# Two dual-stream transformer layers, then two latent and dilated attention layers

A Trainium2 kernel in Tile, and a series of changes to it. Each change is traced through the code, then its result is given.

Weights arrive in pieces through `self.dma`, and `piece` hands `dense`, `out_proj` and the feed-forward loops a `hi` and a `lo` half, which are multiplied as three products into a PSUM bank. ScalarE and VectorE empty the banks into SBUF tiles of the tags `A8`, `S4` and `S2`, whose slots are taken at the first write. Most transposes are not issued at once: they are appended to the list `self.later` and run by `pop` or `flush`, which `dense` calls between pieces and `attention` calls after each `front`. `weave` interleaves a main generator with a side generator at a fixed rate. The framework derives semaphores from the order in which the Python code emits reads and writes, so a queued closure counts only from the place where it is popped.

## The inputs

The reference program's inputs, by name, type and shape:

~~~text
x: float32 [1, 256, 1024]
c: float32 [1, 1024]
ctx: float32 [1, 256, 1024]
c_ctx: float32 [1024]
w_mod: float32 [2, 1024, 6144]
b_mod: float32 [2, 6144]
norm1_g: float32 [2, 1024]
w_in: float32 [2, 1024, 2304]
q_norm_g: float32 [2, 64]
k_norm_g: float32 [2, 64]
lambda_q1: float32 [2, 64]
lambda_k1: float32 [2, 64]
lambda_q2: float32 [2, 64]
lambda_k2: float32 [2, 64]
subln_g: float32 [2, 128]
pool_w: float32 [2, 4, 64, 64]
pool_scale: float32 [2, 256]
conv_dw_w: float32 [2, 31, 256]
conv_dw_b: float32 [2, 256]
conv_ln_g: float32 [2, 256]
conv_ln_b: float32 [2, 256]
w_out: float32 [2, 1024, 1024]
norm2_g: float32 [2, 1024]
w_ffn_in: float32 [2, 1024, 5632]
w_ffn_out: float32 [2, 2816, 1024]
positions_2: int32 [1, 256]
rel_bias_2: float32 [32, 8]
attn_norm_2: float32 [2, 1024]
w_in_2: float32 [2, 1024, 2208]
g_cq_2: float32 [2, 384]
g_ckv_2: float32 [2, 256]
w_uq_2: float32 [2, 384, 768]
w_ukv_2: float32 [2, 256, 1024]
g_mla_q_2: float32 [2, 96]
g_mla_k_2: float32 [2, 96]
g_dil_q_2: float32 [2, 64]
g_dil_k_2: float32 [2, 64]
w_out_2: float32 [2, 1024, 1024]
ffn_norm_2: float32 [2, 1024]
w_up_2: float32 [2, 1024, 5632]
conv_w_2: float32 [2, 3, 5632]
conv_b_2: float32 [2, 5632]
w_down_2: float32 [2, 2816, 1024]
~~~

## The kernel

This version passes the check below. Parts that the changes do not touch are left out, as marked.

~~~python
import math
from contextlib import ExitStack, nullcontext
import numpy as np
import concourse.bass as bass
import concourse.tile as tile
from concourse import mybir
F32 = mybir.dt.float32
F32R = mybir.dt.float32r
BF16 = mybir.dt.bfloat16
I32 = mybir.dt.int32
AF = mybir.ActivationFunctionType
ALU = mybir.AluOpType
AX = mybir.AxisListType
PSUM = mybir.MemoryType.PSUM if hasattr(mybir, "MemoryType") else bass.MemoryType.PSUM
DRAM = bass.MemoryType.DRAM
P = 128
D = 1024
KD = D // P
SEQ = 256
DEPTH = 2
GRID_W = 64
H1, HD = 4, 64
FF = 2816
NF = FF // P
EPS = 1e-6
CONV_K = 31
CPAD = CONV_K // 2
MH, MQK, MNOPE, MROPE = 8, 96, 64, 32
QL, KVL = 384, 256
DH = 8
THETA = 10000.0
MAGIC = float(0x5F3759DF)
RND = float(1.5 * 2 ** 23)
NEG = -1.0e30
LAG = 2
TAPS = 1.4
C_ID, C_COS, C_SIN, C_INVF, C_SELC, C_SELB, NCONST = 0, 128, 256, 384, 400, 402, 402 + 256
def _bucket(rel):
    nb, n = 16, np.abs(rel)
    max_exact = nb // 2
    large = max_exact + (
        np.log(np.maximum(n, 1).astype(np.float32) / np.float32(max_exact)) / np.float32(math.log(1024 / max_exact))
        * np.float32(nb - max_exact)
    ).astype(np.int32)
    large = np.minimum(large, nb - 1)
    return (rel > 0).astype(np.int32) * nb + np.where(n < max_exact, n, large)
# ... lines 47 to 81 left out
class _Kernel:
    def __init__(self, ctx, tc, io, out):
# ... lines 84 to 87 left out
        pool = lambda name, bufs, **kw: ctx.enter_context(tc.tile_pool(name=name, bufs=bufs, **kw))
# ... lines 89 to 104 left out
    def nm(self, s):
        self.n += 1
        return f"{s}{self.n}"
    def A8(self, shape, dt=F32):
        return self.big.tile(shape, dt, tag="A8", name=self.nm("a8_"))
    def S4(self, shape, dt=F32):
        return self.s4.tile(shape, dt, tag="S4", name=self.nm("s4_"))
    def S2(self, shape, dt=F32):
        return self.s2.tile(shape, dt, tag="S2", name=self.nm("s2_"))
    def sm(self, n, dt=F32):
        assert n <= 32
        t = self.small.tile([P, 32], dt, tag="sm", name=self.nm("sm_"))
        return t[:, :n]
    def bank(self, pool="aux"):
        return getattr(self, pool).tile([P, 512], F32, tag=pool, name=self.nm(f"{pool}_"))
    def dma(self, dst, src):
        last = self.last
        with self.tc.issue_after(last) if last is not None else nullcontext():
            i = self.nc.sync.dma_start(dst, src)
        self.last = getattr(i, "ins", i)
    def mm(self, o, lhsT, rhs, start=True, stop=True):
        self.nc.tensor.matmul(o, lhsT, rhs, start=start, stop=stop)
    def rstd(self, ss, n, inv_d):
        g = self.nc.gpsimd
        v, y = self.sm(n), self.sm(n)
        g.tensor_scalar(v, ss, float(inv_d), EPS, op0=ALU.mult, op1=ALU.add)
        g.tensor_tensor(y, v, self.mhalf[:, :n], op=ALU.pow)
        return y
# ... lines 133 to 144 left out
    def pop(self, n=1):
        for _ in range(min(n, len(self.later))):
            self.later.pop(0)()
    def flush(self):
        self.pop(len(self.later))
    def load(self, view, a, b):
        n = a * b
        raw = self.wraw.tile([P, 1024], F32, tag="raw", name=self.nm("raw_"))
        self.dma(raw[:, :n].rearrange("p (a b) -> p a b", a=a), view)
        return raw
    def piece(self, view, a, b):
# ... lines 156 to 158 left out
        hl = self.whl.tile([P, 2, 1024], F32R, tag="hl", name=self.nm("hl_"))
# ... lines 160 to 164 left out
    def wview(self, w, k0, nk, c0, c1):
        return w[k0 * P:(k0 + nk) * P, c0:c1].rearrange("(k p) c -> p k c", p=P)
    def dense(self, stat, nk, w, c0, c1, toks, evac, splits=None, kpp=None, early=False):
        n = c1 - c0
        splits = splits or [(0, n)]
        kpp = kpp or max(1, 1024 // n)
        banks = {(t, j): self.bank("acc") for t in toks for j in range(len(splits))}
        for k0 in range(0, nk, kpp):
            kn = min(kpp, nk - k0)
            hi, lo = self.piece(self.wview(w, k0, kn, c0, c1), kn, n)
            for t in toks:
                for kk in range(kn):
                    k = k0 + kk
                    for j, (s0, s1) in enumerate(splits):
                        o = banks[t, j][:, :s1 - s0]
                        self.mm(o, stat(0, k, t), hi[:, kk, s0:s1], start=(k == 0), stop=False)
                        self.mm(o, stat(0, k, t), lo[:, kk, s0:s1], start=False, stop=False)
                        self.mm(o, stat(1, k, t), hi[:, kk, s0:s1], start=False, stop=(k == nk - 1))
                if early and k0 == 0:
                    self.flush()
                if k0 + kn == nk:
                    for j, (s0, s1) in enumerate(splits):
                        evac(t, j, banks[t, j][:, :s1 - s0])
            if k0 + kn < nk:
                self.pop(-(-len(self.later) * kpp // (nk - k0 - kn)))
            yield
    def transpose4(self, srcs, rows=P):
        b = self.bank()
        for j, s in enumerate(srcs):
            self.nc.tensor.transpose(b[:rows, j * P:(j + 1) * P], s, self.ident)
        return b[:rows, :len(srcs) * P].rearrange("p (j t) -> p j t", t=P)
    def setup(self):
        nc, io = self.nc, self.io
        km = self.cst.tile([P, NCONST], F32, tag="km", name="km")
# ... lines 199 to 208 left out
        self.mean_w = self.cst.tile([P, P], F32, tag="mean_w", name="mean_w")
        nc.gpsimd.memset(self.mean_w, 1.0 / 256.0)
        self.mean_c = self.mean_w[:, 0:1]
        self.ones = self.cst.tile([P, P], F32, tag="ones", name="ones")
        nc.gpsimd.memset(self.ones, 1.0)
        self.mhalf = self.cst.tile([P, 32], F32, tag="mhalf", name="mhalf")
# ... lines 215 to 222 left out
        self.cs = self.cst.tile([P, KD, 4], F32R, tag="cs", name="cs")
        self.csf = self.cst.tile([P, KD, 2], F32, tag="csf", name="csf")
# ... lines 225 to 228 left out
    def columns(self, items, tag):
        nc = self.nc
        n = max(r + ap.shape[0] for r, ap, _ in items)
        rows = self.setp.tile([n, P], F32, tag=f"rows{tag[:3]}", name=self.nm("rows"))
# ... lines 233 to 236 left out
        def turn():
            b = self.bank()
            nc.tensor.transpose(b[:, :n], rows, self.ident[:n, :n])
            cols = self.lay.tile([P, n], F32, tag=tag, name=self.nm(tag))
            nc.vector.tensor_copy(cols, b[:, :n])
            return cols
        return turn
    def ada_bias(self, l, part, dst):
        self.dma(dst, self.io["b_mod"][l:l + 1, part * D:(part + 1) * D].partition_broadcast(P))
# ... lines 246 to 296 left out
    def sums_to_cols(self, dst, bcol):
        for s, acc in self._accs.items():
            b = self.bank()
            for j in range(KD):
                self.mm(b[:, j:j + 1], acc[:, j * P:(j + 1) * P], self.ones[:, 0:1])
            self.nc.vector.tensor_add(dst[:, :, s], b[:, 0:KD], bcol)
    def rows_to_gates(self, gates):
        rows, _ = self._rows
        for n in range(2):
            for s, g in enumerate(gates):
                b = self.bank()
                self.mm(b, self.selb[s], rows[n])
                self.nc.vector.tensor_add(g[:, n * 512:(n + 1) * 512], g[:, n * 512:(n + 1) * 512], b)
    def sums_to_gates(self, gates):
        for s, acc in self._accs.items():
            for n in range(2):
                b = self.bank()
                self.mm(b, self.ones, acc[:, n * 512:(n + 1) * 512])
                self.nc.vector.tensor_add(
                    gates[s][:, n * 512:(n + 1) * 512], gates[s][:, n * 512:(n + 1) * 512], b)
    def gate(self, l, part, slot):
        g = self.gatep.tile([P, D], F32, tag=f"gate{slot}", name=self.nm("gate"), bufs=1)
        self.ada_bias(l, part, g)
        return g
    def mean_square(self, x, keep=False):
        ss, v, y = self.sm(2), self.sm(1), self.sm(1)
        if keep:
            y = self.lay.tile([P, 1], F32, tag=self.nm("rs"), name=self.nm("rs"))
        g = self.nc.gpsimd
        for h in range(2):
            junk = self.junkp.tile([P, 512], BF16, tag="junk", name=self.nm("jk"))
            self.nc.scalar.activation(
                junk, x[:, h * 512:(h + 1) * 512], AF.Square, scale=D ** -0.5, accum_out=ss[:, h:h + 1])
        g.tensor_scalar(v, ss[:, 0:1], ss[:, 1:2], EPS, op0=ALU.add, op1=ALU.add)
        g.tensor_tensor(y, v, self.mhalf[:, :1], op=ALU.pow)
        return y
    def parts(self, T):
        if T > 256:
            return [self.A8([P, 4, T], F32R) for _ in range(2)]
        t = self.A8([P, 2, 4, T], F32R)
        return [t[:, 0], t[:, 1]]
    def norm_out(self, T):
        if T <= 256:
            ts = [self.A8([P, 2, 4, T], F32R) for _ in range(2)]
            return [[t[:, 0], t[:, 1]] for t in ts]
        return [[self.A8([P, 4, T], F32R) for _ in range(2)] for _ in range(2)]
    def norm_front(self, x):
        xs, r = self.S4([P, D]), self.mean_square(x)
        for h in range(2):
            cs = slice(h * 512, (h + 1) * 512)
            self.nc.vector.tensor_scalar(xs[:, cs], x[:, cs], r, None, op0=ALU.mult)
        return xs
    def norm_back(self, x, t, G, S, out):
        nc = self.nc
        i = t * P
        for h in range(2):
            b = self.transpose4([x[:, (4 * h + j) * P:(4 * h + j + 1) * P] for j in range(4)])
            hi, lo = (out[q][h][:, :, i:i + P] for q in range(2))
            if S is None:
                for j in range(4):
                    g = G(t)[:, 4 * h + j:4 * h + j + 1]
                    nc.scalar.activation(hi[:, j, :], b[:, j, :], AF.Identity, scale=g)
                    nc.vector.scalar_tensor_tensor(
                        lo[:, j, :], b[:, j, :], g, hi[:, j, :].bitcast(F32), op0=ALU.mult, op1=ALU.subtract)
            else:
                tmp = self.S2([P, 4, P])
                for j in range(4):
                    k = 4 * h + j
                    g, s = G(t)[:, k:k + 1], S(t)[:, k:k + 1]
                    if j % 2:
                        nc.vector.tensor_scalar(tmp[:, j, :], b[:, j, :], g, s, op0=ALU.mult, op1=ALU.add)
                    else:
                        nc.scalar.activation(tmp[:, j, :], b[:, j, :], AF.Identity, scale=g, bias=s)
                nc.scalar.copy(hi, tmp)
                nc.vector.tensor_sub(lo, tmp, hi.bitcast(F32))
    def norm_T(self, res, toks, G, S, out, scaled=True):
        for t in toks:
            self.norm_back(self.norm_front(res(t)) if scaled else res(t), t, G, S, out)
    def norm_step(self, res, G, S, out):
        def done(t):
            xs = self.norm_front(res(t))
            self.later.append(lambda: self.norm_back(xs, t, G, S, out))
        return done
    def ffn_pair(self, hT, T, w, fp, act, split=False):
        hid = self.A8([P, 2, 2, T], F32R)
        if T > 256:
# ... lines 383 to 388 left out
        def products(dst, h, hi, lo, c0, c1):
            for j in range(2):
                o = dst[j][:, c0:c1]
                for kk in range(4):
                    wh, wl = hi[:, kk, j * P:(j + 1) * P], lo[:, kk, j * P:(j + 1) * P]
                    self.mm(o, wh, hT[0][h][:, kk, c0:c1], start=(h == 0 and kk == 0), stop=False)
                    self.mm(o, wh, hT[1][h][:, kk, c0:c1], start=False, stop=False)
                    self.mm(o, wl, hT[0][h][:, kk, c0:c1], start=False, stop=(h == 1 and kk == 3))
        held = []
        for dst, off in ((g, 0), (u, FF)):
            for h in range(2):
                c0 = off + fp * 256
                hi, lo = self.piece(self.wview(w, 4 * h, 4, c0, c0 + 256), 4, 256)
                if split:
                    products(dst, h, hi, lo, 0, 256)
                    held.append((dst, h, hi, lo))
                    self.flush()
                else:
                    products(dst, h, hi, lo, 0, T)
# ... lines 408 to 415 left out
        def act(f, g, u, hi, lo):
            th = self.S2([P, T])
            nc.scalar.activation(th, g, AF.Tanh, scale=0.5)
            nc.vector.scalar_tensor_tensor(th, th, 1.0, g, op0=ALU.add, op1=ALU.mult)
            nc.vector.scalar_tensor_tensor(th, th, 0.5, u, op0=ALU.mult, op1=ALU.mult)
            nc.scalar.copy(hi, th)
            nc.vector.tensor_sub(lo, th, hi.bitcast(F32))
# ... lines 423 to 441 left out
    def ffn_narrow(self, hT, w1, w2, act, evac, done=None):
        acc = [[self.bank("acc") for _ in range(2)] for _ in range(2)]
        def second(fps, hids):
# ... lines 445 to 448 left out
            for t in range(2):
                for n in range(2):
# ... lines 451 to 457 left out
                    if fps[-1] == NF // 2 - 1:
                        evac(t, n, acc[t][n])
                        self.flush()
                if done is not None and fps[-1] == NF // 2 - 1:
                    done(t)
        hids, last = {}, NF // 2 - 1
        for fp in range(NF // 2):
            yield from self.ffn_pair(hT, 256, w1, fp, act)
            hids[fp] = self._hid
            if 0 < fp < last:
# ... lines 468 to 472 left out
    def ffn_wide(self, hT, w1, w2, act, evac, done):
        def second(acc, fps, hids, n, first, last):
            ps = [self.piece(self.wview(w2, 2 * fp, 2, n * 512, (n + 1) * 512), 2, 512) for fp in fps]
            for t in range(4):
# ... lines 477 to 484 left out
                if last:
                    evac(t, n, acc[t])
                    self.flush()
                    if n == 1 and fps[-1] == NF // 2 - 1:
                        done(t)
        for fps in (range(0, 6), range(6, 11)):
            hids, prev = {}, None
            acc = [self.bank("acc") for _ in range(4)]
            for fp in fps:
                yield from self.ffn_pair(hT, 512, w1, fp, act, split=(fp == 0))
                hids[fp] = self._hid
                if prev is not None:
                    second(acc, [prev], hids, 0, prev == fps[0], False)
                    yield
                prev = fp
            second(acc, [prev], hids, 0, False, True)
            yield
            acc = [self.bank("acc") for _ in range(4)]
            tail = 4 if fps[-1] == 10 else 1
            for fp in fps[:-tail]:
                second(acc, [fp], hids, 1, fp == fps[0], False)
                yield
            second(acc, list(fps[-tail:]), hids, 1, False, True)
            yield
    def setup1(self, l):
# ... lines 510 to 528 left out
        lay = lambda shape, tag: self.lay.tile(
            shape, F32, tag=tag if len(shape) == 4 and shape[1] == 2 or tag == "poolw" else f"{tag}{l}", name=f"{tag}{l}")
        gb = self.setp.tile([P, 6, HD], F32, tag="gb", name=self.nm("gb"))
# ... lines 532 to 538 left out
        S = _Space()
# ... lines 540 to 565 left out
    def modulation(self, S, l, which, gname):
        lay = lambda tag: self.lay.tile([P, 2, KD], F32, tag=f"{tag}{l}{which}", name=f"{tag}{l}{which}")
# ... lines 568 to 574 left out
    def start(self):
# ... lines 576 to 584 left out
        G = self.lay.tile([P, 2, KD], F32, tag="G00", name="G00")
        Sv = self.lay.tile([P, 2, KD], F32, tag="S00", name="S00")
# ... lines 587 to 625 left out
        def products(c):
            hi, lo = self.piece(self.wview(io["w_in"][0], 2 * c, 2, 1792, 2304), 2, 512)
            for j in range(2):
                k = 2 * c + j
# ... lines 630 to 645 left out
        S = self.setup1(0)
# ... lines 647 to 655 left out
        return S, hT
    def qk_chunk(self, S, which, stat, w_in, toks, dstT, rq, gname):
        nc = self.nc
        nt = len(toks)
        s = self.A8([P, nt, 512]) if nt > 2 else self.S4([P, nt, 512])
        ssq = self.sm(32)
        def evac(t, j, b):
            nc.scalar.copy(s[:, t, :], b)
            sq = self.S2([P, 512])
            nc.scalar.activation(sq, b, AF.Square)
            nc.vector.tensor_reduce(ssq[:, t * 8:(t + 1) * 8], sq.rearrange("p (g d) -> p g d", d=HD), AX.X, ALU.add)
# ... lines 667 to 677 left out
        def finish(t):
            if t < 2:
                rope(t)
            if which == 1:
                sv = s[:, t, :].rearrange("p (g d) -> p g d", d=HD)
                nc.vector.tensor_mul(
                    sv, sv, self.rk[:, t * 8:(t + 1) * 8].unsqueeze(2).to_broadcast([P, 8, HD]))
        def turn(t):
            b2 = self.transpose4([s[:, t, j * P:(j + 1) * P] for j in range(4)])
            d = dstT[:, :, t * P:(t + 1) * P]
            if t < 2:
                nc.scalar.copy(d, b2)
            else:
                nc.scalar.activation(d, b2, AF.Identity, scale=S.col(gname))
        c0 = which * 512
        yield from self.dense(stat, KD, w_in, c0, c0 + 512, toks, evac)
        r = self.rstd8(ssq[:, :8 * nt], 8 * nt, 1.0 / HD, HD ** -0.5 if which == 0 else 1.0)
        if which == 0:
            nc.vector.tensor_copy(rq[:, :nt, :], r.rearrange("p (t g) -> p t g", g=8))
        else:
            self.rk = r
        for t in toks:
            finish(t)
            self.later.append(lambda t=t: turn(t))
    def out_proj(self, mstat, w, T, evac, done, first=4):
        k1, k2 = first, 4 - first
        nt = T // P
        toks = range(nt)
        def mms(o, t, k, hi, lo, start, stop):
            self.mm(o, mstat(0, k, t), hi, start=start, stop=False)
            self.mm(o, mstat(0, k, t), lo, start=False, stop=False)
            self.mm(o, mstat(1, k, t), hi, start=False, stop=stop)
        if nt == 2:
            acc = [[self.bank("acc") for _ in range(2)] for _ in toks]
            cs = [slice(0, 512), slice(512, 1024)]
            for k in range(k1, k1 + 4):
                hi, lo = self.piece(self.wview(w, k, 1, 0, D), 1, D)
                for t in toks:
                    for n in range(2):
                        mms(acc[t][n], t, k, hi[:, 0, cs[n]], lo[:, 0, cs[n]], k == k1, False)
                yield
            ps = [self.piece(self.wview(w, k, 1, 0, D), 1, D) for k in range(k2, k2 + 4)]
            for t in toks:
                for n in range(2):
                    for k in range(4):
                        mms(acc[t][n], t, k2 + k, ps[k][0][:, 0, cs[n]], ps[k][1][:, 0, cs[n]], False, k == 3)
                    evac(t, n, acc[t][n])
                self.flush()
                done(t)
            return
        for n in range(2):
            acc = [self.bank("acc") for _ in toks]
            load = lambda k: self.piece(self.wview(w, k, 2, n * 512, (n + 1) * 512), 2, 512)
            if n == 0:
                for k0 in (k1, k1 + 2):
                    hi, lo = load(k0)
                    for t in toks:
                        for j in range(2):
                            mms(acc[t], t, k0 + j, hi[:, j, :], lo[:, j, :], k0 + j == k1, False)
                    yield
            ks = (k2, k2 + 2) if n == 0 else (k1, k1 + 2, k2, k2 + 2)
            ps = [load(k0) for k0 in ks]
            for t in toks:
                for i, k0 in enumerate(ks):
                    for j in range(2):
                        mms(acc[t], t, k0 + j, ps[i][0][:, j, :], ps[i][1][:, j, :],
                            n == 1 and i == 0 and j == 0, i == len(ks) - 1 and j == 1)
                evac(t, n, acc[t])
                self.flush()
                if n == 1:
                    done(t)
    def layer1(self, l, S, xin, hT):
# ... lines 750 to 753 left out
        TQ = len(q_toks) * P
        streams = [0] if last else [0, 1]
        stat = lambda hl, k, t: hT[hl][k // 4][:, k % 4, t * P:(t + 1) * P]
        w_in = io["w_in"][l]
        mB = self.parts(TQ)
        if l > 0:
            conv = self.conv_proj(hT, w_in, TQ, len(streams))
            next(conv)
            self.flush()
            for _ in conv:
                pass
# ... lines 765 to 769 left out
        rq = self.lay.tile([P, 4, 8], F32, tag=f"rq{l}", name=f"rq{l}")
        def main():
            yield from self.qk_chunk(S, 0, stat, w_in, q_toks, qT, rq, "q_norm_g")
            yield from self.qk_chunk(S, 1, stat, w_in, kv_toks, kT, rq, "k_norm_g")
            yield from self.pool_mix(S, stat, w_in, q_toks, band, mB)
            v.append(self.A8([P, 4, 512]))
            yield from self.dense(
                stat, KD, w_in, 1024, 1536, kv_toks, lambda t, j, b: nc.scalar.copy(v[0][:, t, :], b))
        v = []
        self.weave(main(), self.conv_mix(S, TQ, len(streams), mB), TAPS)
        self.flush()
        v = v[0]
        mA = self.parts(TQ)
        mstat = lambda hl, k, t: (mA if k < 4 else mB)[hl][:, k % 4, t * P:(t + 1) * P]
        res = {}
        def add(gts):
            def evac(t, n, b):
                cs = slice(n * 512, (n + 1) * 512)
                tmp = self.S2([P, 512])
                nc.vector.tensor_mul(tmp, b, gts[t // 2][:, cs])
                r = res[t // 2][:, t % 2, cs]
                nc.vector.tensor_add(r, r, tmp)
            return evac
        hT2 = None
        if not last:
            gates = [self.gate(l, 2, s) for s in streams]
            def side():
                yield from self.ada_rows_parts(l, 2)
                self.rows_to_gates(gates)
                for p, d in ((3, 2), (4, 3)):
                    yield from self.ada_rows_parts(l, p)
                    self.rows_to_cols(S.mod[:, d], S.part(p))
            rf = lambda t: res[t // 2][:, t % 2, :]
            out = self.out_proj(mstat, io["w_out"][l], TQ, add(gates), lambda t: done(t))
            def side_all():
                yield from side()
                for _ in range(2):
                    next(out)
                    yield
# ... lines 809 to 835 left out
            def done_ffn(t):
                if t == 0:
                    end["hT"] = self.norm_out(512)
                    end["step"] = self.norm_step(rf, *self.modulation(nxt[0], l + 1, 0, "n1"), end["hT"])
                end["step"](t)
# ... lines 841 to 856 left out
        def side3():
            yield from self.ada_sums(l, 5, [0])
            self.sums_to_gates(g2)
            bias.extend(self.dil_bias())
            nxt.append(self.prepare2(0))
            yield
            yield
            nxt[0].rest()
        bias, nxt, end = [], [], {}
        done = self.norm2(xin, lambda: nxt[0], end)
        self.weave(
            self.ffn_narrow(hT2, io["w_ffn_in"][l], io["w_ffn_out"][l], self.glu(256), add(g2), done), side3(), 0.5)
        return nxt[0], bias, end
    def reload(self, name):
        r = self.A8([P, 2, D])
        for tt in range(2):
            self.dma(r[:, tt, :], self.io[name][0, tt * P:(tt + 1) * P, :])
        return r
    def weave(self, main, side, rate):
        due = 0.0
        for _ in main:
            due += rate
            while due >= 1.0:
                due -= 1.0
                next(side, None)
        for _ in side:
            pass
    def pool_mix(self, S, stat, w_in, q_toks, band, mB):
        nc = self.nc
        def evac(s, b):
# ... lines 887 to 896 left out
            def mix(gp):
                yb = self.bank()
                self.mm(yb[:, 0:256], S.pw[:, gp, :], pT[:, gp, :])
                hi, lo = (mB[q][:, gp, s * 256:(s + 1) * 256] for q in range(2))
                nc.scalar.activation(hi, yb[:, 0:256], AF.Identity, scale=S.col("ps", gp))
                nc.vector.scalar_tensor_tensor(
                    lo, yb[:, 0:256], S.col("ps", gp), hi.bitcast(F32), op0=ALU.mult, op1=ALU.subtract)
# ... lines 904 to 908 left out
        for k0 in range(0, KD, 4):
            hi, lo = self.piece(self.wview(w_in, k0, 4, 1536, 1792), 4, 256)
            for t in q_toks:
                if t // 2 not in banks:
                    banks[t // 2] = self.bank("acc")
                o = banks[t // 2][:, (t % 2) * 256:(t % 2 + 1) * 256]
                for kk in range(4):
                    k = k0 + kk
                    self.mm(o, stat(0, k, t), hi[:, kk, :], start=(k == 0 and t % 2 == 0), stop=False)
                    self.mm(o, stat(0, k, t), lo[:, kk, :], start=False, stop=False)
                    self.mm(o, stat(1, k, t), hi[:, kk, :], start=False, stop=(k == KD - 1 and t % 2 == 1))
                if k0 + 4 == KD and t % 2 == 1:
                    evac(t // 2, banks[t // 2])
            if k0 == 0:
                self.flush()
            yield
    def conv_room(self, ns):
        nc = self.nc
        self.up = up = self.conv.tile([P, 2, ns, SEQ + 2 * CPAD], F32, tag="up", name=self.nm("up"))
        nc.gpsimd.memset(up[:, :, :, 0:CPAD], 0.0)
        nc.gpsimd.memset(up[:, :, :, CPAD + SEQ:], 0.0)
    def conv_gate(self, ct, a, b, T, ns):
        th = self.S2([P, T])
        self.nc.scalar.activation(th, b[:, :T], AF.Tanh, scale=0.5)
        self.nc.vector.scalar_tensor_tensor(
            self.up[:, ct, :, CPAD:CPAD + SEQ], th.rearrange("p (s t) -> p s t", s=ns), 1.0,
            a[:, :T].rearrange("p (s t) -> p s t", s=ns), op0=ALU.add, op1=ALU.mult)
    def conv_proj(self, hT, w_in, T, ns):
        self.conv_room(ns)
        for ct in range(2):
            banks = [self.bank("acc") for _ in range(2)]
            for ab in range(2):
                c0 = 1792 + ab * 256 + ct * P
                hi, lo = self.piece(self.wview(w_in, 0, KD, c0, c0 + P), KD, P)
                o = banks[ab][:, :T]
                for k in range(KD):
# ... lines 945 to 950 left out
    def conv_mix(self, S, T, ns, mB):
# ... lines 952 to 987 left out
        for ct in range(2):
# ... lines 989 to 996 left out
            yield
    def diff_attention(self, S, qT, kT, v, rq, toks, mA, lag):
        nc = self.nc
        obank, den = {}, {}
# ... lines 1001 to 1044 left out
            def turn():
                tb = self.transpose4([on[:, i, :] for i in range(H1)])
                hi, lo = (mA[q][:, :, t * P:(t + 1) * P] for q in range(2))
                nc.scalar.activation(hi, tb, AF.Identity, scale=S.sg)
                nc.vector.scalar_tensor_tensor(lo, tb, S.sg, hi.bitcast(F32), op0=ALU.mult, op1=ALU.subtract)
            self.later.append(turn)
        run = []
        for t in toks:
            for h in range(H1):
                run.append((h, t, front(h, t)))
                if h == 3:
                    self.flush()
                if len(run) > lag:
                    back(*run.pop(0))
# ... lines 1059 to 1062 left out
    def setup2(self):
        nc, io = self.nc, self.io
        pr = self.small.tile([2, P], I32, tag="posr", name="posr", bufs=1)
        self.dma(pr, io["positions_2"].rearrange("o (t p) -> (o t) p", p=P))
        rb = self.small.tile([33, 8], F32, tag="relb", name="relb", bufs=1)
# ... lines 1068 to 1073 left out
        prf = self.small.tile([2, P], F32, tag="posf", name="posf", bufs=1)
# ... lines 1075 to 1097 left out
        self.mcos = self.lay.tile([P, 2, 16], F32, tag="mcos", name="mcos")
        self.msin = self.lay.tile([P, 2, 16], F32, tag="msin", name="msin")
# ... lines 1100 to 1109 left out
        dr = self.dram.tile([8, P, 511], F32, tag="dbias", name="dbias")
# ... lines 1111 to 1121 left out
    def prepare2(self, l):
# ... lines 1123 to 1139 left out
        gb = self.setp.tile([P, 2, MROPE], F32, tag="gb2", name=self.nm("gb"))
        for j, name in enumerate(("g_mla_q_2", "g_mla_k_2")):
            self.dma(gb[:, j, :], io[name][l:l + 1, MNOPE:MQK].partition_broadcast(P))
        S = _Space()
        def rest():
            ca, cb = ta(), tb()
            lay = lambda shape, tag: self.lay.tile(shape, F32, tag=f"{tag}{l}", name=f"{tag}{l}")
# ... lines 1147 to 1166 left out
    def norm2(self, xres, space, end):
        def done(t):
            if t == 0:
                end["hT"], end["rs"] = self.norm_out(SEQ), {}
            gain = space().cols("an", KD)
            x = xres[:, t, :]
            end["rs"][t] = self.mean_square(x, keep=True)
            self.later.append(lambda: self.norm_back(x, t, lambda t: gain, None, end["hT"]))
        return done
    def layer2(self, l, S, xres, bias, begin):
        nc, io = self.nc, self.io
        toks = [0, 1]
        last = l == DEPTH - 1
        hT, rs = begin["hT"], begin["rs"]
        rA, rB, col, wc, kgain, dgain = S.rA, S.rB, S.col, S.wc, S.kgain, S.dgain
        lay = lambda shape, tag: self.lay.tile(shape, F32, tag=f"{tag}{l}", name=f"{tag}{l}")
        def rope(x, which, t, heads):
            tmp = self.S2([P, heads, MROPE])
            for e in range(2):
                sl, so = slice(e * 16, (e + 1) * 16), slice((1 - e) * 16, (2 - e) * 16)
                nc.vector.tensor_mul(
                    tmp[:, :, sl], x[:, :, so], rB[:, which, t, sl].unsqueeze(1).to_broadcast([P, heads, 16]))
            nc.vector.tensor_mul(x, x, rA[:, which, t, :].unsqueeze(1).to_broadcast([P, heads, MROPE]))
            nc.vector.tensor_add(x, x, tmp)
        res = lambda t: xres[:, t, :]
        stat = lambda hl, k, t: hT[hl][k // 4][:, k % 4, t * P:(t + 1) * P]
        w_in = io["w_in_2"][l]
        mm, rstd = self.mm, self.rstd8
        lat = self.A8([P, 2, QL + KVL + MROPE])
        lat = {t: lat[:, t, :] for t in toks}
        ms, skr = {t: self.sm(2) for t in toks}, {t: self.sm(1) for t in toks}
        def square(b, t, n, out):
            jk = self.junkp.tile([P, 512], BF16, tag="junk", name=self.nm("jk"))
            nc.scalar.activation(jk[:, :n], b, AF.Square, scale=rs[t], accum_out=out)
        latT = [self.A8([P, 5, SEQ], F32R) for _ in range(2)]
        def turn_latent(t, q, j0, j1, g):
# ... lines 1203 to 1206 left out
            for j in range(j0, j1):
# ... lines 1208 to 1210 left out
                nc.vector.scalar_tensor_tensor(
                    lo, b[:, j - j0, :], gc, hi.bitcast(F32), op0=ALU.mult, op1=ALU.subtract)
        rl = {t: {} for t in toks}
        def ev_cq(t, j, b):
            nc.scalar.activation(lat[t][:, 0:QL], b, AF.Identity, scale=rs[t])
            square(b, t, QL, ms[t][:, 0:1])
            rl[t][0] = self.rstd(ms[t][:, 0:1], 1, 1.0 / QL)
            self.later.append(lambda: turn_latent(t, 0, 0, 3, "cq"))
        def ev_ckv(t, j, b):
            nc.scalar.activation(lat[t][:, QL:], b, AF.Identity, scale=rs[t])
            square(b[:, 0:KVL], t, KVL, ms[t][:, 1:2])
            square(b[:, KVL:], t, MROPE, skr[t])
            rl[t][1] = self.rstd(ms[t][:, 1:2], 1, 1.0 / KVL)
            self.later.append(lambda: turn_latent(t, 1, 3, 5, "ckv"))
            rope(lat[t][:, QL + KVL:].unsqueeze(1), 1, t, 1)
        dT = self.A8([P, 2, 4, SEQ])
        dqT, dkT = dT[:, 0], dT[:, 1]
        drq = lay([P, 2, 8], "drq")
        def dil_chunk(which, c0, dstT):
            sv = self.S4([P, 2, 512])
            def evac(t, j, b):
                s, sq, ssq = sv[:, t, :], self.S2([P, 512]), self.sm(8)
                nc.scalar.activation(s, b, AF.Identity, scale=rs[t])
                nc.scalar.activation(sq, b, AF.Square, scale=rs[t])
                nc.vector.tensor_reduce(ssq, sq.rearrange("p (g d) -> p g d", d=HD), AX.X, ALU.add)
                r8 = rstd(ssq, 8, 1.0 / HD, HD ** -0.5 if which == 0 else 1.0)
                if which == 0:
                    nc.vector.tensor_copy(drq[:, t, :], r8)
                else:
                    s3 = s.rearrange("p (g d) -> p g d", d=HD)
                    nc.vector.tensor_mul(s3, s3, r8.unsqueeze(2).to_broadcast([P, 8, HD]))
                def turn():
                    b2 = self.transpose4([s[:, j * P:(j + 1) * P] for j in range(4)])
                    d = dstT[:, :, t * P:(t + 1) * P]
                    if which == 0:
                        nc.scalar.copy(d, b2)
                    else:
                        nc.scalar.activation(d, b2, AF.Identity, scale=dgain)
                self.later.append(turn)
            yield from self.dense(stat, KD, w_in, c0, c0 + 512, toks, evac)
        base = QL + KVL + MROPE
        lstat = lambda hl, k, t: latT[hl][:, k, t * P:(t + 1) * P]
        qT, kT = self.A8([P, MH, SEQ]), self.A8([P, MH, SEQ])
# ... lines 1254 to 1269 left out
            def turn(g):
                b2 = self.transpose4([qs[t][:, 4 * g + i, :] for i in range(4)], rows=MQK)
                nc.scalar.copy(qT[0:MQK, 4 * g:4 * g + 4, t * P:(t + 1) * P], b2)
            for g in range(2):
                self.later.append(lambda g=g: turn(g))
        def ev_kv(t, j, b):
            if j == 0:
                if t == 0:
                    kk = self.A8([P, 2, MH, MQK])
                    ks[0], ks[1] = kk[:, 0], kk[:, 1]
                ssk[t] = self.sm(8)
            b3 = b.rearrange("p (h d) -> p h d", d=P)
            hs = slice(4 * j, 4 * j + 4)
            nc.scalar.copy(ks[t][:, hs, 0:MNOPE], b3[:, :, 0:MNOPE])
            nc.scalar.copy(vv[:, 0, t, 256 * j:256 * (j + 1)].rearrange("p (h d) -> p h d", d=64), b3[:, :, MNOPE:])
            sq = self.S2([P, 4, MNOPE])
            nc.scalar.activation(sq, b3[:, :, 0:MNOPE], AF.Square)
            nc.vector.tensor_reduce(ssk[t][:, hs], sq, AX.X, ALU.add)
            if j == 0:
                return
            nc.vector.tensor_scalar(ssk[t], ssk[t], skr[t], None, op0=ALU.add)
            r8 = rstd(ssk[t], 8, 1.0 / MQK)
            nc.vector.tensor_mul(
                ks[t][:, :, 0:MNOPE], ks[t][:, :, 0:MNOPE], r8.unsqueeze(2).to_broadcast([P, MH, MNOPE]))
            nc.vector.tensor_mul(
                ks[t][:, :, MNOPE:], lat[t][:, QL + KVL:].unsqueeze(1).to_broadcast([P, MH, MROPE]),
                r8.unsqueeze(2).to_broadcast([P, MH, MROPE]))
            def turn(g):
                b2 = self.transpose4([ks[t][:, 4 * g + i, :] for i in range(4)], rows=MQK)
                nc.scalar.activation(
                    kT[0:MQK, 4 * g:4 * g + 4, t * P:(t + 1) * P], b2, AF.Identity, scale=kgain[0:MQK])
            for g in range(2):
                self.later.append(lambda g=g: turn(g))
        def drain(g):
            for _ in g:
                pass
        drain(self.dense(stat, KD, w_in, 0, QL, toks, ev_cq, kpp=2, early=True))
        drain(self.dense(stat, KD, w_in, QL, base, toks, ev_ckv, kpp=2))
        drain(self.dense(lstat, 3, io["w_uq_2"][l], 0, 768, toks, ev_q, splits=[(0, 384), (384, 768)]))
        drain(self.dense(lambda hl, k, t: lstat(hl, 3 + k, t), 2, io["w_ukv_2"][l], 0, D, toks, ev_kv,
                         splits=[(0, 512), (512, 1024)]))
        drain(dil_chunk(0, base, dqT))
        mix = [self.A8([P, 8, SEQ], F32R) for _ in range(2)]
        turned = []
        def attention(q_of, k_of, rqt, bias_of, vi):
            st = {}
            def front(t, hp):
                if hp == 0:
                    st[t] = [None, self.sm(8)]
                d = st[t][1]
                sb = self.bank().rearrange("p (h k) -> p h k", h=2)
                for i in range(2):
                    mm(sb[:, i, :], q_of(hp + 2 * i, t), k_of(hp + 2 * i))
                p, mx, nm = self.S2([P, 2, SEQ]), self.sm(2), self.sm(2)
                rr = rqt[:, t, hp:hp + 3:2]
                if bias_of is None:
                    nc.vector.tensor_reduce(mx, sb, AX.X, ALU.max)
                    nc.vector.scalar_tensor_tensor(nm, mx, -1.0, rr, op0=ALU.mult, op1=ALU.mult)
                else:
                    for i in range(2):
                        nc.vector.scalar_tensor_tensor(
                            p[:, i, :], sb[:, i, :], rr[:, i:i + 1], bias_of(hp + 2 * i, t),
                            op0=ALU.mult, op1=ALU.add)
                    nc.vector.tensor_reduce(mx, p, AX.X, ALU.max)
                    nc.vector.tensor_scalar(nm, mx, -1.0, None, op0=ALU.mult)
                for i in range(2):
                    h = hp + 2 * i
                    if bias_of is None:
                        nc.scalar.activation(p[:, i, :], sb[:, i, :], AF.Exp, scale=rr[:, i:i + 1],
                                             bias=nm[:, i:i + 1], accum_out=d[:, h:h + 1])
                    else:
                        nc.scalar.activation(
# ... lines 1342 to 1363 left out
                def turn():
                    tb = self.transpose4([on[:, j * P:(j + 1) * P] for j in range(4)])
                    hi, lo = (mix[q][:, 4 * vi:4 * vi + 4, t * P:(t + 1) * P] for q in range(2))
                    nc.scalar.copy(hi, tb)
                    nc.vector.tensor_sub(lo, tb, hi.bitcast(F32))
                    turned.append(t)
                self.later.append(turn)
            run = []
            for t in toks:
                for hp in (0, 1, 4, 5):
                    run.append(front(t, hp))
                    self.pop()
                    if len(run) > LAG:
                        back(*run.pop(0))
                    yield
            for x in run:
                back(*x)
                yield
        sl = lambda h: slice((h % 2) * 64, (h % 2) * 64 + 64)
        def main():
            yield from attention(
                lambda h, t: qT[0:MQK, h, t * P:(t + 1) * P], lambda h: kT[0:MQK, h, :], mrq, None, 0)
            yield from attention(
                lambda h, t: dqT[sl(h), h // 2, t * P:(t + 1) * P], lambda h: dkT[sl(h), h // 2, :], drq,
                lambda h, t: bias[t][:, h, :], 1)
        def ev_add(t, n, b):
            cs = slice(n * 512, (n + 1) * 512)
            nc.vector.tensor_add(res(t)[:, cs], res(t)[:, cs], b)
        out = self.out_proj(lambda hl, k, t: mix[hl][:, k, t * P:(t + 1) * P],
                            io["w_out_2"][l], SEQ, ev_add, lambda t: done(t), first=0)
        def side():
            yield from dil_chunk(1, base + 512, dkT)
            self.flush()
            yield from self.dense(
                stat, KD, w_in, base + 1024, base + 1536, toks,
                lambda t, j, b: nc.scalar.activation(vv[:, 1, t, :], b, AF.Identity, scale=rs[t]))
            while len(turned) < 2:
                yield
            for _ in range(4):
                next(out)
                yield
                yield
        self.weave(main(), side(), 0.8)
        hT2 = self.norm_out(SEQ)
        done = self.norm_step(res, lambda t: S.cols("fn", KD), None, hT2)
        drain(out)
        self.flush()
        nxt, end = [], {}
        def side2():
            if not last:
                yield
                yield
                nxt.append(self.prepare2(l + 1))
                yield
                yield
                nxt[0].rest()
        self.weave(
            self.ffn_narrow(hT2, io["w_up_2"][l], io["w_down_2"][l], self.conv_glu(wc, lambda f: col("cb", f)), ev_add,
                            self.store if last else self.norm2(xres, lambda: nxt[0], end)), side2(), 0.5)
        return None if last else nxt[0], end
    def run(self):
        self.setup()
        S, hT = self.start()
        S, x, hT = self.layer1(0, S, None, hT)
        self.store = lambda t: self.nc.sync.dma_start(self.out[0, t * P:(t + 1) * P, :], x[:, t, :])
        S, bias, begin = self.layer1(1, S, x, hT)
        for l in range(DEPTH):
            S, begin = self.layer2(l, S, x, bias, begin)
_INS = [
    "x", "c", "ctx", "c_ctx", "w_mod", "b_mod", "norm1_g", "w_in", "q_norm_g", "k_norm_g", "lambda_q1", "lambda_k1",
    "lambda_q2", "lambda_k2", "subln_g", "pool_w", "pool_scale", "conv_dw_w", "conv_dw_b", "conv_ln_g", "conv_ln_b",
    "w_out", "norm2_g", "w_ffn_in", "w_ffn_out", "positions_2", "rel_bias_2", "attn_norm_2", "w_in_2", "g_cq_2",
    "g_ckv_2", "w_uq_2", "w_ukv_2", "g_mla_q_2", "g_mla_k_2", "g_dil_q_2", "g_dil_k_2", "w_out_2", "ffn_norm_2",
    "w_up_2", "conv_w_2", "conv_b_2", "w_down_2",
]
def kernel(**inputs):
    import concourse.bacc as bacc
    from concourse.bass_utils import run_bass_kernel_spmd
    nc = bacc.Bacc("TRN2", target_bir_lowering=False, num_devices=1)
    arrays, io = {}, {}
# ... lines 1444 to 1447 left out
    for full, a in arrays.items():
        io[full[3:-5]] = nc.dram_tensor(full, a.shape, mybir.dt.from_np(a.dtype), kind="ExternalInput").ap()
    out = nc.dram_tensor("out_0_dram", (1, SEQ, D), F32, kind="ExternalOutput").ap()
# ... lines 1451 to 1456 left out
~~~

## The check

Each version is built for the chip and then run in the instruction-level simulator with its race detector on. The run must end, and the outputs must be finite and agree with the reference within bounds. A version can fail by a data race (a PSUM bank conflict among them), a semaphore race, a deadlock, NaN or inf, wrong values, a read of memory that it has not written, or a refusal by the build. The simulator fills memory that was never written with NaN and refuses most reads of bytes that still belong to an earlier tile. Tile gives a tile its slot at its first write; tiles of one tag take their slots in the order in which the code first writes them, while other ready work may be reordered; a deadlock over slots is found when the kernel is built.

## Change 1, to the kernel above

~~~diff
--- before.py
+++ after.py
@@ -1305,10 +1305,11 @@
                 pass
         drain(self.dense(stat, KD, w_in, 0, QL, toks, ev_cq, kpp=2, early=True))
         drain(self.dense(stat, KD, w_in, QL, base, toks, ev_ckv, kpp=2))
+        drain(dil_chunk(0, base, dqT))
         drain(self.dense(lstat, 3, io["w_uq_2"][l], 0, 768, toks, ev_q, splits=[(0, 384), (384, 768)]))
         drain(self.dense(lambda hl, k, t: lstat(hl, 3 + k, t), 2, io["w_ukv_2"][l], 0, D, toks, ev_kv,
                          splits=[(0, 512), (512, 1024)]))
-        drain(dil_chunk(0, base, dqT))
+        drain(dil_chunk(1, base + 512, dkT))
         mix = [self.A8([P, 8, SEQ], F32R) for _ in range(2)]
         turned = []
         def attention(q_of, k_of, rqt, bias_of, vi):
@@ -1392,8 +1393,6 @@
         out = self.out_proj(lambda hl, k, t: mix[hl][:, k, t * P:(t + 1) * P],
                             io["w_out_2"][l], SEQ, ev_add, lambda t: done(t), first=0)
         def side():
-            yield from dil_chunk(1, base + 512, dkT)
-            self.flush()
             yield from self.dense(
                 stat, KD, w_in, base + 1024, base + 1536, toks,
                 lambda t, j, b: nc.scalar.activation(vv[:, 1, t, :], b, AF.Identity, scale=rs[t]))
~~~

The query-side `dil_chunk` call moves ahead of the `w_uq_2` projection, and the key-side call leaves `side()`, with its `self.flush()`, to run just before `mix` is allocated. Two things are to be checked: whether the `A8` slots suffice when `dT` is first written while `lat` and `latT` are still live, and whether the queued `dkT` turns run before the second `attention` reads `dkT`.

When `ev_kv` first writes `kk`, `layer2` holds two `hT` tiles, `lat`, two of `latT`, `dT`, `qT` and `kk`. With `xres`, `vv` and both `bias` tiles also counted as `A8`, that makes twelve. The turns that read `qs` are popped after the first `w_ukv_2` piece, before `kk`. `ffn_wide` already keeps six `hid` tiles for both `n`, four tiles of `norm_out(512)` and two residual tiles. Twelve slots therefore cover it, and `kT` and `mix` come after the last reads of `lat` and `latT`.

The key-side `dense` has four pieces with `kpp` 2. Four `kT` turns from `ev_kv` stand in `self.later` before it, and it pops 2, 1 and 1, so `kT` is complete before the first `attention`. Its last piece queues two `dkT` turns.

Each `front` is followed by `self.pop()`, so the first two fronts run them. The second `attention` starts only after ten yields of the first. `dkT` is written before `k_of` reads it, without the removed `self.flush()`.

Verdict: it passes the check.

Result: the version passed the check.

## Change 2, to the kernel above

~~~diff
--- before.py
+++ after.py
@@ -1303,7 +1303,7 @@
         def drain(g):
             for _ in g:
                 pass
-        drain(self.dense(stat, KD, w_in, 0, QL, toks, ev_cq, kpp=2, early=True))
+        drain(self.dense(stat, KD, w_in, 0, QL, toks, ev_cq, kpp=2))
         drain(self.dense(stat, KD, w_in, QL, base, toks, ev_ckv, kpp=2))
         drain(self.dense(lstat, 3, io["w_uq_2"][l], 0, 768, toks, ev_q, splits=[(0, 384), (384, 768)]))
         drain(self.dense(lambda hl, k, t: lstat(hl, 3 + k, t), 2, io["w_ukv_2"][l], 0, D, toks, ev_kv,
~~~

The first `dense` call of `layer2`, which computes the `ev_cq` columns, no longer passes `early=True`, so it does not flush `self.later` during its first weight piece. Two things are to be checked: whether the `norm_back` queued for token 1 writes its `hT` columns before that `dense` reads them, and whether every `turn_latent` queued by `ev_cq` runs before `lstat` reads its part of `latT`.

In the closing `second` of `ffn_narrow`, `done(0)` queues the `norm_back` of token 0, and the `self.flush()` after token 1's first `evac` runs it. `done(1)` queues token 1's `norm_back` after the last flush. In `layer2` the first piece covers k = 0 and 1 and multiplies token 0, then token 1. The flush under `if early and k0 == 0:` ran between the two. Without it, `stat(0, 0, 1)` reads columns 128 to 255 of `hT[0][0]` while their writer is still in `self.later`. The `pop` in `dense` comes only after both tokens.

The two `turn_latent` closures of `ev_cq` are queued at k0 = 6. The next `dense` pops ceil(2·2/6) = 1 and ceil(1·2/4) = 1, so both run before `lstat` reads; this place holds.

The `hT` tile already has its slot from token 0's write, so token 1's columns are bytes that an earlier `A8` tile left there. The matmul reads them unwritten; a chip would multiply the stale numbers.

Verdict: it reads memory that it has not written, or goes out of bounds.

Result: the version read memory that it had not written, or went out of bounds.

~~~text
RuntimeError: Attempt to read data for sbuf tensor a8_1341_8574 (id: 1065) accessed memory that's potentially conflicting with
  - a8_1216_7403 (line 109, 
~~~

## Change 3, to the kernel above

~~~diff
--- before.py
+++ after.py
@@ -1305,6 +1305,7 @@
                 pass
         drain(self.dense(stat, KD, w_in, 0, QL, toks, ev_cq, kpp=2, early=True))
         drain(self.dense(stat, KD, w_in, QL, base, toks, ev_ckv, kpp=2))
+        drain(dil_chunk(0, base, dqT))
         drain(self.dense(lstat, 3, io["w_uq_2"][l], 0, 768, toks, ev_q, splits=[(0, 384), (384, 768)]))
         drain(self.dense(lambda hl, k, t: lstat(hl, 3 + k, t), 2, io["w_ukv_2"][l], 0, D, toks, ev_kv,
                          splits=[(0, 512), (512, 1024)]))
@@ -1403,7 +1404,7 @@
                 next(out)
                 yield
                 yield
-        self.weave(main(), side(), 0.8)
+        self.weave(main(), side(), 0.9)
         hT2 = self.norm_out(SEQ)
         done = self.norm_step(res, lambda t: S.cols("fn", KD), None, hT2)
         drain(out)
~~~

A `dil_chunk(0, base, dqT)` call is added before the `w_uq_2` projection, the existing later call stays, and the `weave` rate of `main()` and `side()` rises to 0.9. Two things are to be checked: whether the `A8` slots suffice with `dT` first written while `lat` and `latT` are live, and whether `side()` at that rate finishes `dkT` and `vv[:, 1]` before the second `attention` reads them.

The added call's two `dqT` turns are popped after the first two of the three `w_uq_2` pieces, so `dT` takes its slot before `qT` and `kk`. At `kk` the live tiles are two of `hT`, `lat`, two of `latT`, `dT`, `qT` and `kk`, and twelve with `xres`, `vv` and both `bias` tiles. The turns on `qs` have run by then. `ffn_wide` holds as many: six `hid`, four of `norm_out(512)`, two residual tiles. The slots suffice.

One `attention` yields ten times: eight fronts and two for the rest of `run`. `side()` spends steps 1 to 4 on `dkT`, flushes at the start of step 5, and writes `vv[:, 1]` in step 8. At 0.9 it has taken 5 steps after main step 6 (5.4) and 8 after step 9 (8.1). The second `attention` begins at main step 11, behind both. The `next(out)` calls stay behind `while len(turned) < 2:`, so the faster `side()` still reads `mix` only after both turns of the first `attention`.

The call that stays pops the four `kT` turns as 2, 1 and 1 before the first `attention`, and its own two turns run after the first two fronts, rewriting `dqT` with equal values.

Verdict: it passes the check.

Result: the version passed the check.
